# Finer-grained start of the channel phase: the first token block loaded in quarters, the norm gain on its own semaphore, and hand-offs of the normalised activations in pairs of k-tiles

A Trainium2 kernel in raw Bass, reviewed for correctness before it was run.

## The reference

~~~python
import math
import jax, jax.numpy as jnp
from jax import lax
import numpy as np
D_MODEL = 1024
BATCH = 1
SEQ = 2048
DEPTH = 1
D_MIX = 2 * D_MODEL
S5_WIDTH = D_MIX // 4
S5_GROUP = 16
S5_GROUPS = S5_WIDTH // S5_GROUP
S5_STATE = 64
S5_DT_MIN = 1e-3
S5_DT_MAX = 1e-1
SSD_HEADDIM = 64
SSD_WIDTH = 3 * D_MIX // 8
SSD_HEADS = SSD_WIDTH // SSD_HEADDIM
SSD_GROUPS = 2
SSD_STATE = 128
SSD_CONV = 4
SSD_CHUNK = 128
SSD_XBC = SSD_WIDTH + 2 * SSD_GROUPS * SSD_STATE
MLSTM_WIDTH = D_MIX - S5_WIDTH - SSD_WIDTH
MLSTM_HEADS = 6
MLSTM_VDIM = MLSTM_WIDTH // MLSTM_HEADS
MLSTM_QKDIM = MLSTM_VDIM // 2
MLSTM_QK = MLSTM_HEADS * MLSTM_QKDIM
MLSTM_CONV = 4
MLSTM_CHUNK = 64
D_FF = ((8 * D_MODEL // 3 + 255) // 256) * 256
NORM_EPS = 1e-6
IN_SPLIT_SIZES = (S5_WIDTH, SSD_WIDTH, SSD_XBC, SSD_HEADS, 2 * MLSTM_QK, MLSTM_WIDTH,
                  MLSTM_HEADS, MLSTM_HEADS, MLSTM_WIDTH)
D_IN = sum(IN_SPLIT_SIZES)
kernel_name = "hybrid_s5_ssd_mlstm_parallel_heads"
def _f32(a):
    return a.astype(jnp.float32)
def rmsnorm(x, g):
    xf = _f32(x)
    y = xf * lax.rsqrt(jnp.mean(xf * xf, axis=-1, keepdims=True) + NORM_EPS) * _f32(g)
    return y.astype(x.dtype)
def causal_conv(x, w, b):
    k = w.shape[0]
    y = lax.conv_general_dilated(x, w[:, None, :], window_strides=(1,), padding=[(k - 1, 0)],
                                 dimension_numbers=('NWC', 'WIO', 'NWC'),
                                 feature_group_count=x.shape[-1])
    return y + b
def s5_mixer(u, lam_re, lam_im, log_step, b_re, b_im, c_re, c_im, d_skip, w_glu, b_glu):
    bsz, seq, _ = u.shape
    ug = u.reshape(bsz, seq, S5_GROUPS, S5_GROUP)
    step = jnp.exp(log_step)[:, None]
    mag = jnp.exp(lam_re * step)
    ang = lam_im * step
    a_re = mag * jnp.cos(ang)
    a_im = mag * jnp.sin(ang)
    den = lam_re * lam_re + lam_im * lam_im
    nr = a_re - 1.0
    f_re = (nr * lam_re + a_im * lam_im) / den
    f_im = (a_im * lam_re - nr * lam_im) / den
    bb_re = f_re[..., None] * b_re - f_im[..., None] * b_im
    bb_im = f_re[..., None] * b_im + f_im[..., None] * b_re
    bu_re = jnp.einsum('blgh,gph->lbgp', ug, bb_re)
    bu_im = jnp.einsum('blgh,gph->lbgp', ug, bb_im)
    shp = (seq, 1, S5_GROUPS, S5_STATE)
    ar_t = jnp.broadcast_to(a_re[None, None], shp)
    ai_t = jnp.broadcast_to(a_im[None, None], shp)
    def combine(left, right):
        ar_l, ai_l, br_l, bi_l = left
        ar_r, ai_r, br_r, bi_r = right
        ar = ar_r * ar_l - ai_r * ai_l
        ai = ar_r * ai_l + ai_r * ar_l
        br = ar_r * br_l - ai_r * bi_l + br_r
        bi = ar_r * bi_l + ai_r * br_l + bi_r
        return ar, ai, br, bi
    _, _, s_re, s_im = lax.associative_scan(combine, (ar_t, ai_t, bu_re, bu_im), axis=0)
    y = jnp.einsum('lbgp,ghp->blgh', s_re, c_re) - jnp.einsum('lbgp,ghp->blgh', s_im, c_im)
    y = (y + d_skip * ug).reshape(bsz, seq, S5_WIDTH)
    g = jax.nn.gelu(y)
    return g * jax.nn.sigmoid(g @ w_glu + b_glu)
def ssd_mixer(z, xbc, dt_raw, conv_w, conv_b, dt_bias, a_log, d_skip, norm_g):
    bsz, seq, _ = z.shape
    hpg = SSD_HEADS // SSD_GROUPS
    q = SSD_CHUNK
    nc = seq // q
    xbc = jax.nn.silu(causal_conv(xbc, conv_w, conv_b))
    xs, bm, cm = jnp.split(xbc, [SSD_WIDTH, SSD_WIDTH + SSD_GROUPS * SSD_STATE], axis=-1)
    dt = jax.nn.softplus(dt_raw + dt_bias)
    a = -jnp.exp(a_log).reshape(SSD_GROUPS, hpg)
    x = xs.reshape(bsz, nc, q, SSD_GROUPS, hpg, SSD_HEADDIM)
    bm = bm.reshape(bsz, nc, q, SSD_GROUPS, SSD_STATE)
    cm = cm.reshape(bsz, nc, q, SSD_GROUPS, SSD_STATE)
    dtc = dt.reshape(bsz, nc, q, SSD_GROUPS, hpg)
    xdt = x * dtc[..., None]
    acs = jnp.cumsum(dtc * a, axis=2)
    causal = jnp.tril(jnp.ones((q, q), dtype=bool))
    seg = acs[:, :, :, None] - acs[:, :, None]
    decay = jnp.exp(jnp.where(causal[:, :, None, None], seg, -jnp.inf))
    cb = jnp.einsum('bclgn,bcsgn->bclsg', cm, bm)
    y_diag = jnp.einsum('bclsg,bclsgj,bcsgjp->bclgjp', cb, decay, xdt)
    decay_end = jnp.exp(acs[:, :, -1:] - acs)
    states = jnp.einsum('bcsgn,bcsgj,bcsgjp->bcgjpn', bm, decay_end, xdt)
    chunk_decay = jnp.exp(acs[:, :, -1])
    def step(h, inp):
        st, dec = inp
        return h * dec[..., None, None] + st, h
    h0 = jnp.zeros((bsz, SSD_GROUPS, hpg, SSD_HEADDIM, SSD_STATE), xdt.dtype)
    _, h_prev = lax.scan(step, h0, (jnp.moveaxis(states, 1, 0), jnp.moveaxis(chunk_decay, 1, 0)))
    h_prev = jnp.moveaxis(h_prev, 0, 1)
    y_off = jnp.einsum('bclgn,bcgjpn,bclgj->bclgjp', cm, h_prev, jnp.exp(acs))
    y = y_diag + y_off + x * d_skip.reshape(SSD_GROUPS, hpg)[..., None]
    y = y.reshape(bsz, seq, SSD_WIDTH) * jax.nn.silu(z)
    y = rmsnorm(y.reshape(bsz, seq, SSD_GROUPS, SSD_WIDTH // SSD_GROUPS),
                norm_g.reshape(SSD_GROUPS, SSD_WIDTH // SSD_GROUPS))
    return y.reshape(bsz, seq, SSD_WIDTH)
def mlstm_mixer(qk, v, i_raw, f_raw, o_raw, conv_w, conv_b, b_i, b_f):
    bsz, seq, _ = v.shape
    hh, dk, dv, t = MLSTM_HEADS, MLSTM_QKDIM, MLSTM_VDIM, MLSTM_CHUNK
    nc = seq // t
    qk = jax.nn.silu(causal_conv(qk, conv_w, conv_b))
    q, k = jnp.split(qk, [MLSTM_QK], axis=-1)
    q = q.reshape(bsz, nc, t, hh, dk)
    k = k.reshape(bsz, nc, t, hh, dk) * (dk ** -0.5)
    v = v.reshape(bsz, nc, t, hh, dv)
    log_i = (i_raw + b_i).reshape(bsz, nc, t, hh)
    log_f = jax.nn.log_sigmoid(f_raw + b_f).reshape(bsz, nc, t, hh)
    bcum = jnp.cumsum(log_f, axis=2)
    causal = jnp.tril(jnp.ones((t, t), dtype=bool))
    dmat = bcum[:, :, :, None, :] - bcum[:, :, None, :, :] + log_i[:, :, None, :, :]
    dmat = jnp.where(causal[:, :, None], dmat, -jnp.inf)
    w_end = bcum[:, :, -1:, :] - bcum + log_i
    a_loc = jnp.max(w_end, axis=2)
    e_end = jnp.exp(w_end - a_loc[:, :, None])
    c_loc = jnp.einsum('bcsh,bcshk,bcshv->bchkv', e_end, k, v)
    n_loc = jnp.einsum('bcsh,bcshk->bchk', e_end, k)
    g_chunk = bcum[:, :, -1]
    def step(carry, inp):
        c_st, n_st, m_st = carry
        c_l, n_l, a_l, g = inp
        m_new = jnp.maximum(g + m_st, a_l)
        s_old = jnp.exp(g + m_st - m_new)
        s_new = jnp.exp(a_l - m_new)
        c_new = s_old[..., None, None] * c_st + s_new[..., None, None] * c_l
        n_new = s_old[..., None] * n_st + s_new[..., None] * n_l
        return (c_new, n_new, m_new), (c_st, n_st, m_st)
    init = (jnp.zeros((bsz, hh, dk, dv), v.dtype), jnp.zeros((bsz, hh, dk), v.dtype),
            jnp.zeros((bsz, hh), v.dtype))
    xs = (jnp.moveaxis(c_loc, 1, 0), jnp.moveaxis(n_loc, 1, 0),
          jnp.moveaxis(a_loc, 1, 0), jnp.moveaxis(g_chunk, 1, 0))
    _, (c_prev, n_prev, m_prev) = lax.scan(step, init, xs)
    c_prev = jnp.moveaxis(c_prev, 0, 1)
    n_prev = jnp.moveaxis(n_prev, 0, 1)
    m_prev = jnp.moveaxis(m_prev, 0, 1)
    w_inter = bcum + m_prev[:, :, None, :]
    m_row = jnp.maximum(w_inter, jnp.max(dmat, axis=3))
    s_inter = jnp.exp(w_inter - m_row)
    p = jnp.exp(dmat - m_row[:, :, :, None, :])
    qk_s = jnp.einsum('bcthk,bcshk->bctsh', q, k) * p
    num = (jnp.einsum('bctsh,bcshv->bcthv', qk_s, v)
           + s_inter[..., None] * jnp.einsum('bcthk,bchkv->bcthv', q, c_prev))
    den = jnp.sum(qk_s, axis=3) + s_inter * jnp.einsum('bcthk,bchk->bcth', q, n_prev)
    den = jnp.maximum(jnp.abs(den), jnp.exp(-m_row))
    h = (num / den[..., None]).reshape(bsz, seq, MLSTM_WIDTH)
    return jax.nn.sigmoid(o_raw) * h
def hybrid_layer(x, norm_pre_mix, w_in, s5_lambda_re, s5_lambda_im, s5_log_step, s5_b_re, s5_b_im,
                 s5_c_re, s5_c_im, s5_d, s5_w_glu, s5_b_glu, ssd_conv_w, ssd_conv_b, ssd_dt_bias,
                 ssd_a_log, ssd_d, ssd_norm, mlstm_conv_w, mlstm_conv_b, mlstm_b_i, mlstm_b_f,
                 w_out, norm_post_mix, norm_pre_ffn, w_gate, w_up, w_down, norm_post_ffn):
    h = rmsnorm(x, norm_pre_mix)
    proj = _f32(h @ w_in)
    offs = list(np.cumsum(IN_SPLIT_SIZES)[:-1])
    u, z, xbc, dt_raw, qk, v, i_raw, f_raw, o_raw = jnp.split(proj, [int(o) for o in offs], axis=-1)
    y_a = s5_mixer(u, _f32(s5_lambda_re), _f32(s5_lambda_im), _f32(s5_log_step), _f32(s5_b_re),
                   _f32(s5_b_im), _f32(s5_c_re), _f32(s5_c_im), _f32(s5_d), _f32(s5_w_glu), _f32(s5_b_glu))
    y_b = ssd_mixer(z, xbc, dt_raw, _f32(ssd_conv_w), _f32(ssd_conv_b), _f32(ssd_dt_bias),
                    _f32(ssd_a_log), _f32(ssd_d), _f32(ssd_norm))
    y_c = mlstm_mixer(qk, v, i_raw, f_raw, o_raw, _f32(mlstm_conv_w), _f32(mlstm_conv_b),
                      _f32(mlstm_b_i), _f32(mlstm_b_f))
    mix = jnp.concatenate([y_a, y_b, y_c], axis=-1).astype(x.dtype) @ w_out
    x = x + rmsnorm(mix, norm_post_mix)
    h = rmsnorm(x, norm_pre_ffn)
    ff = (jax.nn.silu(h @ w_gate) * (h @ w_up)) @ w_down
    return x + rmsnorm(ff, norm_post_ffn)
def setup_inputs(seed: int = 0) -> dict:
    key = jax.random.key(seed)
    ks = iter(jax.random.split(key, 32))
    nrm = lambda shape, s: jax.random.normal(next(ks), shape, jnp.float32) * s
    gain = lambda shape: 1.0 + nrm(shape, 0.02)
    L_ = DEPTH
    n_idx = jnp.arange(S5_STATE, dtype=jnp.float32)
    log_dt_ssd = jax.random.uniform(next(ks), (L_, SSD_HEADS), jnp.float32,
                                    math.log(1e-3), math.log(1e-1))
    dt_ssd = jnp.exp(log_dt_ssd)
    return {
        "x": nrm((BATCH, SEQ, D_MODEL), 1.0),
        "norm_pre_mix": gain((L_, D_MODEL)),
        "w_in": nrm((L_, D_MODEL, D_IN), D_MODEL ** -0.5),
        "s5_lambda_re": -0.5 + nrm((L_, S5_GROUPS, S5_STATE), 0.01),
        "s5_lambda_im": jnp.pi * n_idx + nrm((L_, S5_GROUPS, S5_STATE), 0.01),
        "s5_log_step": jax.random.uniform(next(ks), (L_, S5_GROUPS), jnp.float32,
                                          math.log(S5_DT_MIN), math.log(S5_DT_MAX)),
        "s5_b_re": nrm((L_, S5_GROUPS, S5_STATE, S5_GROUP), (2 * S5_GROUP) ** -0.5),
        "s5_b_im": nrm((L_, S5_GROUPS, S5_STATE, S5_GROUP), (2 * S5_GROUP) ** -0.5),
        "s5_c_re": nrm((L_, S5_GROUPS, S5_GROUP, S5_STATE), (2 * S5_STATE) ** -0.5),
        "s5_c_im": nrm((L_, S5_GROUPS, S5_GROUP, S5_STATE), (2 * S5_STATE) ** -0.5),
        "s5_d": nrm((L_, S5_GROUPS, S5_GROUP), 1.0),
        "s5_w_glu": nrm((L_, S5_WIDTH, S5_WIDTH), S5_WIDTH ** -0.5),
        "s5_b_glu": nrm((L_, S5_WIDTH), 0.01),
        "ssd_conv_w": nrm((L_, SSD_CONV, SSD_XBC), SSD_CONV ** -0.5),
        "ssd_conv_b": nrm((L_, SSD_XBC), 0.01),
        "ssd_dt_bias": dt_ssd + jnp.log(-jnp.expm1(-dt_ssd)),
        "ssd_a_log": jnp.log(jax.random.uniform(next(ks), (L_, SSD_HEADS), jnp.float32, 1.0, 16.0)),
        "ssd_d": 1.0 + nrm((L_, SSD_HEADS), 0.1),
        "ssd_norm": gain((L_, SSD_WIDTH)),
        "mlstm_conv_w": nrm((L_, MLSTM_CONV, 2 * MLSTM_QK), MLSTM_CONV ** -0.5),
        "mlstm_conv_b": nrm((L_, 2 * MLSTM_QK), 0.01),
        "mlstm_b_i": nrm((L_, MLSTM_HEADS), 0.1),
        "mlstm_b_f": jnp.linspace(3.0, 6.0, MLSTM_HEADS, dtype=jnp.float32) + nrm((L_, MLSTM_HEADS), 0.1),
        "w_out": nrm((L_, D_MIX, D_MODEL), D_MIX ** -0.5),
        "norm_post_mix": gain((L_, D_MODEL)),
        "norm_pre_ffn": gain((L_, D_MODEL)),
        "w_gate": nrm((L_, D_MODEL, D_FF), D_MODEL ** -0.5),
        "w_up": nrm((L_, D_MODEL, D_FF), D_MODEL ** -0.5),
        "w_down": nrm((L_, D_FF, D_MODEL), D_FF ** -0.5),
        "norm_post_ffn": gain((L_, D_MODEL)),
    }
def reference(x, norm_pre_mix, w_in, s5_lambda_re, s5_lambda_im, s5_log_step, s5_b_re, s5_b_im,
              s5_c_re, s5_c_im, s5_d, s5_w_glu, s5_b_glu, ssd_conv_w, ssd_conv_b, ssd_dt_bias,
              ssd_a_log, ssd_d, ssd_norm, mlstm_conv_w, mlstm_conv_b, mlstm_b_i, mlstm_b_f,
              w_out, norm_post_mix, norm_pre_ffn, w_gate, w_up, w_down, norm_post_ffn):
    for l in range(DEPTH):
        x = hybrid_layer(x, norm_pre_mix[l], w_in[l], s5_lambda_re[l], s5_lambda_im[l], s5_log_step[l],
                         s5_b_re[l], s5_b_im[l], s5_c_re[l], s5_c_im[l], s5_d[l], s5_w_glu[l],
                         s5_b_glu[l], ssd_conv_w[l], ssd_conv_b[l], ssd_dt_bias[l], ssd_a_log[l],
                         ssd_d[l], ssd_norm[l], mlstm_conv_w[l], mlstm_conv_b[l], mlstm_b_i[l],
                         mlstm_b_f[l], w_out[l], norm_post_mix[l], norm_pre_ffn[l], w_gate[l],
                         w_up[l], w_down[l], norm_post_ffn[l])
    return x
_drawn_inputs = setup_inputs
def setup_inputs(seed=0):
    import zlib
    import numpy as np
    out = dict(_drawn_inputs(seed))
    spreads = {}
    factors = {'s5_lambda_re': 64.0,
     's5_lambda_im': 30.904,
     's5_log_step': 31.352,
     's5_b_re': 43.368,
     's5_b_im': 43.56,
     's5_c_re': 43.048,
     's5_c_im': 43.312,
     's5_b_glu': 64.0,
     'ssd_conv_b': 5.16,
     'ssd_norm': 3.878,
     'mlstm_conv_b': 30.948,
     'mlstm_b_i': 64.0,
     'norm_post_mix': 3.47,
     'norm_pre_ffn': 3.367,
     'norm_post_ffn': 18.262}
    for name, (base, spread) in spreads.items():
        noise = np.random.default_rng([zlib.crc32(name.encode()), seed]).standard_normal(out[name].shape)
        drawn = base * np.exp(spread * noise) if base else spread * noise
        out[name] = __import__('jax').numpy.asarray(drawn.astype(out[name].dtype))
    for name, factor in factors.items():
        out[name] = (out[name] * factor).astype(out[name].dtype)
    return out
~~~

## The kernel before

This version passed the check below.

Parts that the change does not touch are left out, as marked.

~~~python
import math
from contextlib import ExitStack
import concourse.bass as bass
import numpy as np
from concourse import mybir
F32 = mybir.dt.float32
F32R = mybir.dt.float32r
ALU = mybir.AluOpType
ACT = mybir.ActivationFunctionType
ds = bass.ds
P = 128
T, D = 2048, 1024
KD = D // P
TT = T // P
NB = 512
BLK = T // NB
EPS = 1e-6
TINY = 1e-37
S5W, S5G, S5H, S5P = 512, 32, 16, 64
XW, HS, HD, NG, NS = 768, 12, 64, 2, 128
VW, HM, DK, DV = 768, 6, 64, 128
DMIX = 2048
FF = 2816
FT = FF // P
UT, CT, CTT = 4, 16, 12
CH0 = 6
J = 8
NCH = T // J
QT = NB // P
def scope(nc, ctx):
# ... lines 31 to 36 left out
    def sb(name, shape, dt=F32):
        return ctx.enter_context(nc.sbuf_tensor(name, shape, dt))
    def ps(name, shape, dt=F32):
        return ctx.enter_context(nc.psum_tensor(name, shape, dt))
    def sem(name):
        sems.append(nc.alloc_semaphore(name=name))
# ... lines 43 to 63 left out
Q = S5G // 2
TWO_PI = 2 * math.pi
TURN = (6.28125, float(np.float32(TWO_PI - 6.28125)), float(TWO_PI - 6.28125 - np.float32(TWO_PI - 6.28125)))
MAGIC = 1.5 * 2.0 ** 23
PADK = (2 * J - 1) * S5H
JH = J * S5H
TAB_AT, WT_AT, CA_AT = 0, 2 * NCH, 2 * NCH + 2 * P
REC = CA_AT + 2 * (J + 1) * S5H
EIGHTHS = Q // 2
def phase_channels(nc, x_t, gain_pre, w_chan, conv_w, conv_b, ident, lam_re, lam_im, log_step, b_re, b_im, c_re, c_im, skip,
                   h_hi, h_lo, u_dram, conv_dram, tok_dram, rec_dram, kern_dram, gate_rows, rho):
    TILES = UT + 1 + CT
    GATE, FIRST = UT, UT + 1
    RING = 4
# ... lines 78 to 81 left out
    with ExitStack() as ctx:
# ... lines 83 to 86 left out
        arena, rstd = sb("c_arena", [P, 18 * NB - 4 * PADK + NB]), sb("c_rstd", [P, 2, NB])
        xs = arena[:, 0:12 * NB].rearrange("p (s k t) -> p s k t", s=3, t=NB)
        sq = arena[:, 12 * NB:16 * NB].rearrange("p (s k t) -> p s k t", s=2, t=NB)
        conv = arena[:, 0:RING * NB].rearrange("p (s t) -> p s t", t=NB)
# ... lines 91 to 100 left out
        ca = cut(4 * (J + 1) * S5H).rearrange("p (q r m) -> p q r m", q=2, r=2)
        tab = cut(4 * NCH).rearrange("p (q r c) -> p q r c", q=2, r=2)
        wt = cut(NB)
        kern = rstd[0:S5H].rearrange("h b t -> h (b t)")[:, 0:4 * PADK].rearrange("h (g m) -> h g m", g=4)
        small = sb("c_small", [P, 18, Q])
        (lre, lim, lst, stp, mag, ang, turns, red_s, red_c, sin, cos, t0, t1, t2, t3, f_re, f_im, den) = (
            small[:, i] for i in range(18))
        pow_re, pow_im = sb("c_pow_re", [P, Q, J + 1]), sb("c_pow_im", [P, Q, J + 1])
        rev_re, rev_im = sb("c_rev_re", [P, Q, J]), sb("c_rev_im", [P, Q, J])
        skip_sb, diag_sb = sb("c_skip", [S5H, S5G]), sb("c_diag", [S5H, 4, S5H])
        cw, cb, gain, ident_sb = sb("c_cw", [P, CT, 4]), sb("c_cb", [P, CT]), sb("c_gain", [P, KD]), sb("c_ident", [P, P])
        ones, eps, zeros = sb("c_ones", [P, P]), sb("c_eps", [P, 1]), sb("c_zeros", [P, 3])
        banks, tr_banks = ps("c_banks", [P, RING, NB]), ps("c_tr_banks", [P, 2, NB])
        wt_bank, odd_bank = ps("c_wt_bank", [P, NB]), ps("c_odd_bank", [S5H, NB])
        k_banks = [bank[0:S5H, 0:2 * P].rearrange("h (q m) -> h q m", q=2) for bank in (wt_bank, odd_bank)]
        const_in, set_ok, act_chain, dve_chain = (sem("c_" + s) for s in ("const_in", "set_ok", "act_chain", "dve_chain"))
        x_in = [sem("c_x_in%d" % i) for i in range(2 * BLK)]
        w_in, lam_in, s5_in = sem("c_w_in"), sem("c_lam_in"), sem("c_s5_in")
        step_ok, expo_ok, mag_ok, angle_ok, trig_ok = (
            sem("c_" + s) for s in ("step_ok", "expo_ok", "mag_ok", "angle_ok", "trig_ok"))
        w_ok, wt_tr, wt_ok, ca_ok, k_mm, kern_ok, tab_ok = (
            sem("c_" + s) for s in ("w_ok", "wt_tr", "wt_ok", "ca_ok", "k_mm", "kern_ok", "tab_ok"))
        wt_sent, ca_sent, kern_sent, tab_sent = (sem("c_" + s) for s in ("wt_sent", "ca_sent", "kern_sent", "tab_sent"))
        sq_ok, ones_mm, rstd_ok, hraw_ok, hhi_ok, hlo_ok = (
            sem("c_" + s) for s in ("sq_ok", "ones_mm", "rstd_ok", "hraw_ok", "hhi_ok", "hlo_ok"))
        whi_ok, wlo_ok, mm_ok, evac_ok, acc_ok, silu_ok, tr_ok, tok_ok = (
            sem("c_" + s) for s in ("whi_ok", "wlo_ok", "mm_ok", "evac_ok", "acc_ok", "silu_ok", "tr_ok", "tok_ok"))
        u_sent = tuple(sem("c_u_sent%d" % b) for b in range(RING))
        conv_sent = tuple(sem("c_conv_sent%d" % b) for b in range(RING))
        tok_sent = (sem("c_tok_sent0"), sem("c_tok_sent1"))
        block = ctx.enter_context(nc.Block())
        @block.sync
        def _(sp):
            def load_x(i):
                if i >= 3:
                    sp.wait_ge(hlo_ok, i - 2)
                sp.dma_start(xs[:, i % 3], x_t[i // 2, :, i % 2 * KD // 2:(i % 2 + 1) * KD // 2, :]).then_inc(x_in[i], 16)
            def load_w(n):
                if n >= 1:
# ... lines 140 to 144 left out
                sp.dma_start(rec_dram[2 * e:2 * e + 2, :, at:at + width].rearrange("q p m -> p q m"), part).then_inc(sent, 16)
            def send_kern(e):
                sp.wait_ge(kern_ok, e + 1)
                for j in range(J):
                    window = slice((J - 1 - j) * S5H, (2 * J - 1 - j) * S5H)
                    sp.dma_start(kern_dram[4 * e:4 * e + 4].rearrange("g (h j) m -> j h g m", j=J)[j], kern[:, :, window]
                                 ).then_inc(kern_sent, 16)
            def setup(c):
                e, s = divmod(c, 8)
                if s == 5 and e < EIGHTHS:
                    send_record(e, WT_AT, wt.rearrange("p (q m) -> p q m", q=2), wt_sent, wt_ok)
                    send_record(e, CA_AT, ca.rearrange("p q r m -> p q (r m)"), ca_sent, ca_ok)
                elif s == 0 and e >= 1:
                    send_record(e - 1, TAB_AT, tab.rearrange("p q r c -> p q (r c)"), tab_sent, tab_ok)
                    send_kern(e - 1)
            load_x(0)
            load_x(1)
            load_w(0)
            sp.dma_start(gain[:], gain_pre).then_inc(const_in, 16)
            for dst, src in ((lre, lam_re), (lim, lam_im), (lst, log_step)):
                sp.dma_start(dst, src).then_inc(lam_in, 16)
            load_x(2)
            load_w(1)
            for dst, src in ((cw, conv_w), (cb, conv_b), (ident_sb, ident)):
                sp.dma_start(dst[:], src).then_inc(const_in, 16)
            load_x(3)
            load_x(4)
            load_w(2)
            load_x(5)
            def send_u(n, q):
                p = piece(n, q)
                sp.wait_ge(evac_ok, p + 1)
                sp.dma_start(u_dram[n * P:(n + 1) * P, :, q * NB // J:(q + 1) * NB // J],
                             row[:, p % RING, 0:NB].rearrange("p (j c) -> p j c", j=J)).then_inc(u_sent[p % RING], 16)
# ... lines 179 to 189 left out
            for q in range(BLK):
                send_u(0, q)
                send_u(1, q)
                if q == 0:
                    load_x(6)
                    load_x(7)
            sp.wait_ge(hlo_ok, 2 * BLK)
            for dst, src in ((br, b_re), (bi, b_im), (cr, c_re), (ci, c_im), (skip_sb[:], skip)):
# ... lines 198 to 216 left out
            sp.wait_ge(kern_sent, 16 * J * EIGHTHS)
            for b in range(RING):
                sp.wait_ge(u_sent[b], 16 * UT * BLK // RING)
                sp.wait_ge(conv_sent[b], 16 * (CT - CH0) * BLK // RING)
            for b in range(2):
                sp.wait_ge(tok_sent[b], 16 * CTT * BLK // 2)
        @block.scalar
        def _(act):
            chain = Chain(act, act_chain)
            def upper(n):
                act.wait_ge(w_in, 16 * (n + 1))
                if n >= 2:
                    act.wait_ge(mm_ok, done(n - 2))
                nc.scalar.activation(w_hi[:, n % 2], w_raw[:], ACT.Copy).then_inc(whi_ok, 1)
            def squares(i):
                act.wait_ge(x_in[i], 16)
                for s in (2 * i, 2 * i + 1):
                    if s >= 2:
                        act.wait_ge(ones_mm, s - 1)
                    nc.scalar.activation(sq[:, s % 2], xs[:, i % 3, s % 2 * 2:s % 2 * 2 + 2], ACT.Square).then_inc(sq_ok, 1)
            def roots(q):
                act.wait_ge(ones_mm, 4 * q + 4)
                chain(nc.scalar.activation(rstd[:, q % 2], tr_banks[:, q % 2, :], ACT.Ln, scale=1.0 / D, bias=eps[:]))
                nc.scalar.activation(rstd[:, q % 2], rstd[:, q % 2], ACT.Exp, scale=-0.5).then_inc(rstd_ok, 1)
            def upper_h(q, half):
                ks = slice(half * KD // 2, (half + 1) * KD // 2)
                act.wait_ge(hraw_ok, 2 * q + half + 1)
                nc.scalar.activation(h_hi[:, ks, q * NB:(q + 1) * NB], xs[:, (2 * q + half) % 3],
                                     ACT.Copy).then_inc(hhi_ok, 1)
            def evac(n, q):
                p = piece(n, q)
                s = p % RING
                c = p - BLK * FIRST
                act.wait_ge(mm_ok, p + 1)
                if n < UT:
                    if p >= RING:
                        act.wait_ge(u_sent[s], 16 * (p // RING))
                    ins = nc.scalar.activation(row[:, s, 0:NB].rearrange("p (j c) -> p c j", j=J),
                                               banks[:, s, :].rearrange("p (c j) -> p c j", j=J), ACT.Copy)
                elif n == GATE:
                    ins = nc.scalar.activation(gate_rows[:, q * NB:(q + 1) * NB], banks[:, s, :], ACT.Copy)
                else:
                    if c < RING:
                        act.wait_ge(u_sent[s], 16 * UT * BLK // RING)
                    else:
                        act.wait_ge(acc_ok, c - RING + 1)
                    nc.scalar.activation(row[:, s, 0:3], zeros[:] if q == 0 else row[:, (p - 1) % RING, NB:NB + 3], ACT.Copy)
                    ins = nc.scalar.activation(row[:, s, 3:NB + 3], banks[:, s, :], ACT.Copy)
                step(act, ins, evac_ok, p + 1)
            def silu(c):
# ... lines 267 to 272 left out
            def wt_out(e):
                act.wait_ge(wt_tr, e + 1)
                if e >= 1:
                    act.wait_ge(wt_sent, 16 * e)
                nc.scalar.activation(wt, wt_bank[:], ACT.Copy).then_inc(wt_ok, 1)
            nc.scalar.preload_act_table_set("natural_log_exp_and_others")
            squares(0)
# ... lines 280 to 282 left out
            nc.scalar.activation(stp, lst, ACT.Exp).then_inc(step_ok, 1)
            act.wait_ge(set_ok, 1)
            roots(0)
            upper_h(0, 0)
# ... lines 287 to 313 left out
                    if c >= 0 and c % 8 == 3:
                        wt_out(c // 8)
            silu(BLK * CT - 1)
        @block.vector
        def _(dve):
            chain = Chain(dve, dve_chain)
            def lower(n):
                dve.wait_ge(whi_ok, n + 1)
                nc.vector.tensor_tensor(w_lo[:, n % 2], w_raw[:], w_hi[:, n % 2].bitcast(F32), ALU.subtract
                                        ).then_inc(wlo_ok, 1)
            def scaled(q, half):
                dve.wait_ge(rstd_ok, q + 1)
                for k in range(KD // 2):
                    x, at = xs[:, (2 * q + half) % 3, k], half * KD // 2 + k
                    ins = nc.vector.scalar_tensor_tensor(x, x, gain[:, at:at + 1], rstd[:, q % 2], ALU.mult, ALU.mult)
                ins.then_inc(hraw_ok, 1)
            def lower_h(q, half):
                at = (slice(None), slice(half * KD // 2, (half + 1) * KD // 2), slice(q * NB, (q + 1) * NB))
                dve.wait_ge(hhi_ok, 2 * q + half + 1)
                nc.vector.tensor_tensor(h_lo[at], xs[:, (2 * q + half) % 3], h_hi[at].bitcast(F32), ALU.subtract
                                        ).then_inc(hlo_ok, 1)
            def taps(c):
                m, s = c // BLK, c % RING
                dve.wait_ge(evac_ok, BLK * FIRST + c + 1)
                if c >= RING:
                    if m - 1 < CTT:
                        dve.wait_ge(tr_ok, c - RING + 1)
                    if m - 1 >= CH0:
                        dve.wait_ge(conv_sent[s], 16 * (m - CH0))
                chain(nc.vector.tensor_scalar(conv[:, s], row[:, s, 3:NB + 3], cw[:, m, 3:4], cb[:, m:m + 1], ALU.mult,
                                              ALU.add))
                for k in (2, 1, 0):
                    ins = nc.vector.scalar_tensor_tensor(conv[:, s], row[:, s, k:NB + k], cw[:, m, k:k + 1], conv[:, s],
                                                         ALU.mult, ALU.add)
# ... lines 348 to 437 left out
            def setup(c):
                e, s = divmod(c, 8)
                qs = slice(2 * e, 2 * e + 2)
                if s == 1:
                    if e >= 1:
# ... lines 443 to 475 left out
                    dve.wait_ge(k_mm, e + 1)
                    if e >= 1:
                        dve.wait_ge(kern_sent, 16 * J * e)
                    for g in range(2):
                        chain(nc.vector.tensor_copy(kern.rearrange("h (q g) m -> h g q m", g=2)[:, g, :, (J - 1) * S5H:],
                                                    k_banks[g]))
                    chain(tt(diag_sb[:], ident_sb[0:S5H, 0:S5H].unsqueeze(1).to_broadcast([S5H, 4, S5H]),
                             skip_sb[:, 4 * e:4 * e + 4].unsqueeze(2).to_broadcast([S5H, 4, S5H]), mul))
                    lag = kern[:, :, (J - 1) * S5H:J * S5H]
                    tt(lag, lag, diag_sb[:], add).then_inc(kern_ok, 1)
            nc.vector.memset(zeros[:], 0.0)
            nc.vector.memset(eps[:], EPS)
            nc.vector.memset(ones[:], 1.0).then_inc(set_ok, 1)
            lower(0)
            exponent()
            dve.wait_ge(const_in, 64)
            for q in range(BLK):
                for half in range(2):
                    scaled(q, half)
                for half in range(2):
                    lower_h(q, half)
                if q == 0:
                    lower(1)
            lower(2)
            angles()
            for n in range(2, TILES):
                for q in range(BLK):
                    c = BLK * (n - FIRST) + q
                    if q == 0 and n + 1 < TILES:
                        lower(n + 1)
                    if q == 0 and n == 2:
                        powers()
                        inputs()
# ... lines 509 to 516 left out
        def _(pe):
            def sums(q):
                if q >= 2:
                    pe.wait_ge(rstd_ok, q - 1)
                for s in range(4):
                    pe.wait_ge(sq_ok, 4 * q + s + 1)
                    for k in range(2):
                        last = nc.tensor.matmul(tr_banks[:, q % 2, :], ones[:], sq[:, s % 2, k, :],
                                                start=s == 0 and k == 0, stop=s == 3 and k == 1)
                    last.then_inc(ones_mm, 1)
            def first_products(q):
                p = piece(0, q)
                if p >= RING:
                    pe.wait_ge(evac_ok, p - RING + 1)
                bank, cols = banks[:, p % RING, :], slice(q * NB, (q + 1) * NB)
                for k in range(KD):
                    if k % (KD // 2) == 0:
                        pe.wait_ge(hhi_ok, 2 * q + k // (KD // 2) + 1)
                    for w in (w_hi, w_lo):
                        nc.tensor.matmul(bank, w[:, 0, k, :], h_hi[:, k, cols], start=k == 0 and w is w_hi, stop=False)
                for k in range(KD):
                    if k % (KD // 2) == 0:
                        pe.wait_ge(hlo_ok, 2 * q + k // (KD // 2) + 1)
                    last = nc.tensor.matmul(bank, w_hi[:, 0, k, :], h_lo[:, k, cols], start=False, stop=k == KD - 1)
                last.then_inc(mm_ok, 1)
            def products(n, q):
                p = piece(n, q)
                if q == 0:
                    pe.wait_ge(wlo_ok, n + 1)
                if p >= RING:
                    pe.wait_ge(evac_ok, p - RING + 1)
                for k in range(KD):
                    for j, (w, h) in enumerate(((w_hi, h_hi), (w_hi, h_lo), (w_lo, h_hi))):
                        last = nc.tensor.matmul(banks[:, p % RING, :], w[:, n % 2, k, :], h[:, k, q * NB:(q + 1) * NB],
                                                start=k == 0 and j == 0, stop=k == KD - 1 and j == 2)
# ... lines 552 to 561 left out
            def setup(c):
# ... lines 563 to 573 left out
                elif s == 5:
                    pe.wait_ge(ca_ok, e + 1)
                    pe.wait_ge(wt_ok, e + 1)
                    for g in range(2):
                        lanes = slice(g * S5P, (g + 1) * S5P)
                        for q in range(2):
                            for r, b_in in enumerate((bbr, bbi)):
                                last = nc.tensor.matmul(k_banks[g][:, q, :],
                                                        b_in[lanes, 2 * e + q, :], ca[lanes, q, r, 0:J * S5H],
                                                        start=r == 0, stop=r == 1)
                    last.then_inc(k_mm, 1)
            pe.wait_ge(set_ok, 1)
            sums(0)
            pe.wait_ge(wlo_ok, 1)
            for q in range(BLK):
                first_products(q)
                if q + 1 < BLK:
                    sums(q + 1)
                products(1, q)
            pe.wait_ge(const_in, 64)
            for n in range(2, TILES):
                for q in range(BLK):
                    products(n, q)
                    c = BLK * (n - FIRST) + q
                    if c >= 2:
                        transposes(c - 2)
                    if c >= 0:
                        setup(c)
ROWS = 64
FR, IR = 32, 64
NBC = HS + HM
UNITS_T = 9
GROUPS_T = 5
SLOTS = BLK * UNITS_T * 4
def phase_tokens(nc, w_tok, h_hi, h_lo, gate_rows, rho, rec_dram, kern_dram, u_dram, g_dram, gate_bias, gate_sign, gate_log, ident,
                 w_glu, b_glu, tokmaj_dram, rows_dram, decay_dram, tokc_dram, yhi_dram, ylo_dram):
    UNITS = BLK * UNITS_T
    QT = NB // P
    WIDTH = (NB, NB, NB, NB, NB // 2)
    PARTS = (((ACT.Silu, 0, 0, NB),),
             ((ACT.Silu, 0, NB, NB // 2), (ACT.Copy, NB // 2, XW + VW + NB, NB // 2)),
             ((ACT.Copy, 0, XW + VW, NB),),
             ((ACT.Sigmoid, 0, XW, NB),),
             ((ACT.Sigmoid, 0, XW + NB, NB // 2),))
    GATE_STEP = 9
    S5_SLOT, S5_STEP = 40, 3
    GLU_SLOT, GLU_STEP = 98, 12
    CH = NB // P
    with ExitStack() as ctx:
# ... lines 623 to 640 left out
        kern = at(2 * REC, 4 * P).rearrange("p (b g m) -> p b g m", b=2, g=2)
        xs = at(2624, 2 * NB).rearrange("p (b g c) -> p b g c", b=2, g=2)
        prod = at(3648, 4 * NCH).rearrange("p (r c) -> p r c", r=4)
        rot = at(4672, 2 * NCH).rearrange("p (r c) -> p r c", r=2)
# ... lines 645 to 656 left out
        out_sent = (sem("t_out_sent0"), sem("t_out_sent1"))
        const_in, dve_chain, act_chain = sem("t_const_in"), sem("t_dve_chain"), sem("t_act_chain")
        neg_a_ok, abs_ok, exp_ok, one_plus_ok, ln_ok, args_ok, factors_ok, cols_ok, tr_ok, tokc_ok = (
            sem("t_" + s) for s in ("neg_a_ok", "abs_ok", "exp_ok", "one_plus_ok", "ln_ok", "args_ok", "factors_ok", "cols_ok",
# ... lines 661 to 667 left out
        block = ctx.enter_context(nc.Block())
        f, s_ = slice(FR, FR + HM), slice(0, HS)
        def chunks(a):
            return a.rearrange("p (c t) -> p c t", t=P)
# ... lines 672 to 692 left out
        def _(sp):
            def load(unit, half):
                cols = slice(half * 2 * NB, (half + 1) * 2 * NB)
                if unit:
                    sp.wait_ge(wlo_ok, 2 * (unit - 1) + half + 1)
# ... lines 698 to 721 left out
            def load_glu():
                sp.wait_ge(out_mm, Q)
                sp.dma_start(wg, w_glu).then_inc(wg_in, 16)
            def load_g(b, ks):
                if b == 0:
                    sp.wait_ge(y_sent, 16 * J * Q)
                else:
                    sp.wait_ge(glu_mm, UT * b)
                    sp.wait_ge(y_ok, UT * (b - 1) + ks[-1] + 1)
                for k in ks:
                    sp.dma_start(g[:, k].rearrange("p (j c) -> p j c", j=J),
# ... lines 733 to 742 left out
            for dst, src in ((bias[:], gate_bias), (sign[:], gate_sign), (alog[:], gate_log), (ident_sb[:], ident), (bg[:], b_glu)):
                sp.dma_start(dst, src).then_inc(const_in, 16)
            load(1, 0)
            load(1, 1)
# ... lines 747 to 800 left out
        def _(act):
            chain = Chain(act, act_chain)
            def upper(unit, half):
                cols = slice(half * 2 * NB, (half + 1) * 2 * NB)
                act.wait_ge(raw_in[half], 16 * (unit + 1))
                if unit >= 2:
                    finished(act, unit - 2)
                nc.scalar.activation(w_hi[:, unit % 2, cols], raw[:, cols], ACT.Copy).then_inc(whi_ok, 1)
            def evac(e):
                act.wait_ge(tile_mm, e + 1)
# ... lines 811 to 815 left out
            def gates(slot):
# ... lines 817 to 819 left out
                if r == 0:
                    if c == 0:
                        act.wait_ge(const_in, 80)
                        nc.scalar.activation(neg_a[:], alog[:], ACT.Exp).then_inc(neg_a_ok, 1)
                    act.wait_ge(abs_ok, c + 1)
# ... lines 825 to 837 left out
                elif r == 8:
# ... lines 839 to 841 left out
                    for half in range(2):
                        nc.scalar.activation(tokc[:, half * NB:(half + 1) * NB], side[:, half, :], ACT.Copy).then_inc(tokc_ok, 1)
            def gelu(q):
                act.wait_ge(out_mm, q + 1)
# ... lines 846 to 848 left out
            def glu_gate(n):
# ... lines 850 to 855 left out
                if n:
                    act.wait_ge(part_sent, 32 * n)
                nc.scalar.activation(y_hi.bitcast(F32R), y, ACT.Copy).then_inc(yhi_ok, 1)
            upper(0, 0)
            upper(0, 1)
# ... lines 861 to 876 left out
        def _(dve):
# ... lines 878 to 885 left out
            def gates(slot):
# ... lines 887 to 890 left out
                if r == 0:
                    if c == 0:
                        dve.wait_ge(const_in, 80)
                        chain(nc.vector.memset(mask, 1.0))
                        chain(nc.vector.memset(chunks(mask)[:, :, 0:1], 0.0))
# ... lines 896 to 990 left out
        def _(pe):
            def products(unit, t):
# ... lines 993 to 999 left out
                for k in range(ks):
                    if t == 0 and k % (ks // 2) == 0:
                        pe.wait_ge(wlo_ok, 2 * unit + k // (ks // 2) + 1)
                    cols = slice(k * width, (k + 1) * width)
                    for j, (h, w) in enumerate(((h_hi, w_hi), (h_lo, w_hi), (h_hi, w_lo))):
# ... lines 1005 to 1010 left out
            def gates(slot):
                c, r = divmod(slot, GATE_STEP)
                if c >= BLK or r != 8:
                    return
                pe.wait_ge(const_in, 80)
                pe.wait_ge(cols_ok, c + 1)
                if c:
# ... lines 1018 to 1073 left out
B_T, C_T, K_T, Q_T = (0, 1), (2, 6), 3, 7
X_C, B_C, K_C = 0, XW, XW + NG * NS + NS
HG = HS // NG
GW = HG * HD
HP = HM // 2
DA = DV + 1
NT = (XW + VW) // P
LOADS = 4
MH = 3
MASKED = (12, 15, 0, 3, 6, 9)
KM = DMIX // P
WG, WM = 4, 2
GK = XW // P
def phase_mixers(nc, tokc_dram, gate_rows, rows_dram, decay_dram, conv_dram, tok_dram, tokmaj_dram, ssd_skip, norm_gain, ident,
                 w_out, yhi_dram, ylo_dram, first_dram):
    w_tiles = w_out.rearrange("(k p) m -> p k m", p=P)
    with ExitStack() as ctx:
# ... lines 1091 to 1139 left out
        def _(sp):
            for dst, src in ((skip[:], ssd_skip.partition_broadcast(P)), (gain[:], norm_gain),
                             (ident_sb[:], ident), (tok_cols[:].rearrange("p c k r -> p (c k r)"),
                                                    tokc_dram.rearrange("p b n -> p (b n)")),
                             (decay[:].rearrange("p h c -> p (h c)"),
                              decay_dram[0:HS].rearrange("h c -> (h c)").partition_broadcast(P))):
                sp.dma_start(dst, src).then_inc(const_in, 16)
            for e in range(2):
                sp.dma_start(decay_m[e * DK:(e + 1) * DK],
                             decay_dram[HS:NBC].rearrange("(i e) c -> e i c", e=2)[e].partition_broadcast(DK)
                             ).then_inc(const_in, 16)
            for c in range(TT):
                b, tok = c % 2, slice(c * P, (c + 1) * P)
# ... lines 1153 to 1172 left out
        def _(act):
# ... lines 1174 to 1207 left out
            def upper_y(c, n):
# ... lines 1209 to 1212 left out
                nc.scalar.activation(y_hi[:, c % 2, 4 * n:4 * n + 4, :].rearrange("p a t -> p (a t)"), tr_bank[:],
                                     ACT.Copy).then_inc(yhi_ok, 1)
            def send_y(c):
                act.wait_ge(yhi_ok, 3 * (c + 1))
# ... lines 1217 to 1225 left out
            nc.scalar.preload_act_table_set("natural_log_exp_and_others")
            act.wait_ge(const_in, 16 * 7)
            exponentials(0, HS, NBC)
            exponentials(0, 0, HG)
# ... lines 1230 to 1257 left out
        def _(pool):
# ... lines 1259 to 1261 left out
            step(pool, nc.gpsimd.memset(va[:, :, :, DV:DA], 1.0), set_ok, 1)
            pool.wait_ge(const_in, 16 * 7)
            def masked(c):
                pool.wait_ge(bc_in[c % 2], (c // 2 + 1) * 16)
# ... lines 1266 to 1288 left out
        def _(dve):
# ... lines 1290 to 1310 left out
            dve.sem_inc(c_ok, 1)
            dve.wait_ge(const_in, 16 * 7)
            dve.wait_ge(set_ok, 1)
            for c in range(TT + 1):
                b = c % 2
# ... lines 1316 to 1382 left out
        def _(pe):
            mm = nc.tensor.matmul
            pe.wait_ge(const_in, 16 * 7)
            def project(c, first, last):
                if c < 0:
# ... lines 1388 to 1479 left out
def phase_out(nc, x, w_out, norm_gain, gain_mix, gain_ffn, ident, yhi_dram, ylo_dram, first_dram, x1_dram, hq_dram):
    x_tiles = x[0].rearrange("(n p) d -> n p d", p=P)
    w_tiles = w_out.rearrange("(k p) m -> p k m", p=P)
    with ExitStack() as ctx:
        sb, ps, sem = scope(nc, ctx)
        GROUPS = KM // WG + 1
# ... lines 1486 to 1509 left out
        def _(sp):
# ... lines 1511 to 1524 left out
            for dst, src in ((gain_row[:], gain_mix.partition_broadcast(P)), (gain_col[:], gain_ffn), (ident_sb[:], ident)):
                sp.dma_start(dst, src).then_inc(const_in, 16)
            load_w(2)
            load_w(3)
# ... lines 1529 to 1532 left out
        def _(pool):
            def load(n):
                if n >= 2:
                    pool.wait_ge(x1_ok, n - 1)
                tok = slice(n * P, (n + 1) * P)
                pool.dma_start(xt[:, n % 2], x_tiles[n]).then_inc(x_in[n % 2], 16)
                pool.dma_start(first[:, n % 2], first_dram[tok, :]).then_inc(x_in[n % 2], 16)
            load(0)
            load(1)
# ... lines 1542 to 1563 left out
        def _(act):
# ... lines 1565 to 1607 left out
            for g in range(GROUPS):
                upper(g)
            act.wait_ge(const_in, 48)
            for n in range(TT):
                statistics(n)
                scaled(n)
        @block.vector
        def _(dve):
# ... lines 1616 to 1630 left out
            for g in range(GROUPS):
# ... lines 1632 to 1639 left out
                ins.then_inc(wlo_ok, 1)
            dve.wait_ge(const_in, 48)
            for n in range(TT):
                b = n % 2
                dve.wait_ge(mm_ok, n + 1)
                dve.wait_ge(x_in[b], 32 * (n // 2 + 1))
                step(dve, tt(work[:, 0:NB], first[:, b], banks[:, b, 0, :], ALU.add), sum_ok, n + 1)
                dve.wait_ge(ssq_ok, n + 1)
# ... lines 1648 to 1666 left out
        def _(pe):
# ... lines 1668 to 1688 left out
            products(0)
            pe.wait_ge(const_in, 48)
            for n in range(1, TT):
                products(n)
                transposes(n - 1)
            transposes(TT - 1)
FU = FT // 2
STEPS = 7
UPS = 2 * FU
H_OF = (0, 1, 4, 3, 5, 2, 6)
S_OF = (4, 0, 1, 3, 2, 6, 5)
W_RING, RAW_RING, D_RING, S_RING, X_RING = 3, 6, 12, 8, 8
DSTEPS = STEPS * FU
T_OF = (None, 0, 2, None, 1, None, 3)
QUAD_UNITS = tuple(range(1, FU - 1)) + (FU + 1, FU + 2)
ENDING = (0, 1, 2, 3, 4, 5, 6, 7, 8, 9, 10, 12, 11, 13, 14, 15)
def phase_ffn(nc, w_gu, w_dn, gain_post, hq_dram, sop_dram, top_dram, x1_dram, out):
    out_tiles = out[0].rearrange("(n p) d -> n p d", p=P)
    HALF = 2 * NB
    with ExitStack() as ctx:
        _, ps, sem = scope(nc, ctx)
        stat = ctx.enter_context(nc.sbuf_tensor("f_stat", [P, 6, TT], F32))
        with ExitStack() as upper_ctx:
            def up_sb(name, shape, dt=F32):
                return upper_ctx.enter_context(nc.sbuf_tensor(name, shape, dt))
# ... lines 1714 to 1717 left out
        def sb(name, shape, dt=F32):
            return ctx.enter_context(nc.sbuf_tensor(name, shape, dt))
# ... lines 1720 to 1724 left out
        BX, BY, BZ, BW = (banks[:, 2 * i:2 * i + 2, :] for i in range(4))
# ... lines 1726 to 1845 left out
        def _(pool):
            def load(n):
                if n >= X_RING:
                    pool.wait_ge(sent[n % X_RING], 16)
                pool.dma_start(x1[:, n % X_RING], x1_dram[n * P:(n + 1) * P, :]).then_inc(x_in[n % X_RING], 16)
            pool.wait_ge(a_ok, 8 * UPS)
            for slot in range(STEPS):
                pool.wait_ge(a_sent[slot], 16 * UPS)
            for n in range(X_RING):
                load(n)
            pool.dma_start(gain_row[:], gain_post.partition_broadcast(P)).then_inc(const_in, 16)
            for at, f in enumerate(ENDING[:-1]):
                pool.wait_ge(res_ok, at + 1)
# ... lines 1859 to 1864 left out
        def _(act):
            chain = Chain(act, act_chain)
            def upper_h(b, s):
                for half in range(2):
# ... lines 1869 to 1872 left out
                    nc.scalar.activation(bop[:, s, 0, 2 * half:2 * half + 2, :].rearrange("p k t -> p (k t)"), part, ACT.Copy
                                         ).then_inc(hhi_ok, 1)
            def upper_w(t):
                n, s = divmod(t, STEPS)
# ... lines 1877 to 1886 left out
                if t >= W_RING:
                    act.wait_ge(mm_ok, t - W_RING + 1)
                nc.scalar.activation(w_op[:, t % W_RING, 0], src, ACT.Copy).then_inc(whi_ok, 1)
            def evict(t):
                n, s = divmod(t, STEPS)
# ... lines 1892 to 1897 left out
                elif slot >= 2:
                    act.wait_ge(hlo_ok, 10)
                nc.scalar.activation(snap[:, slot], bank, ACT.Copy).then_inc(snap_ok, 1)
            def silu(t):
                n, s = divmod(t, STEPS)
# ... lines 1903 to 1907 left out
            def upper_d(d):
# ... lines 1909 to 1914 left out
                act.wait_ge(d_in[d % S_RING], 32 * (d // S_RING + 1))
                nc.scalar.activation(d_op[:, d % D_RING, 0:2], d_raw[:, d % S_RING], ACT.Copy).then_inc(dhi_ok, 1)
            def evict_d(p, g):
                b, i = divmod(p, STEPS)
                act.wait_ge(dmm_ok, FU * (p + 1))
                if b and g == 0:
                    act.wait_ge(res_ok, 2 * QT * b - (QT if i == 0 else 0))
                nc.scalar.activation((c11, c22)[i][:, g], banks[:, p % 2 * QT + g, :], ACT.Copy).then_inc(aev_ok, 1)
            def first_half(f):
                b, late, g = f // (2 * QT), f // QT % 2, f % QT
# ... lines 1925 to 1976 left out
        def _(dve):
            chain = Chain(dve, dve_chain)
            tt, stt, sub, add = nc.vector.tensor_tensor, nc.vector.scalar_tensor_tensor, ALU.subtract, ALU.add
            def lower_h(b, s):
                for half in range(2):
                    part, _, _ = staging(b, s, half)
                    dve.wait_ge(hhi_ok, 2 * (STEPS * b + s) + half + 1)
                    ks = slice(2 * half, 2 * half + 2)
                    tt(bop[:, s, 1, ks, :].rearrange("p k t -> p (k t)"), part,
                       bop[:, s, 0, ks, :].rearrange("p k t -> p (k t)").bitcast(F32), sub).then_inc(hlo_ok, 1)
            def lower_w(t):
                n, s = divmod(t, STEPS)
# ... lines 1989 to 2072 left out
            def finish(f):
                late, g, at = f // QT % 2, f % QT, ENDING.index(f)
                left, right = ((c11, c12), (u, c22))[late]
                dve.wait_ge(const_in, 16)
                dve.wait_ge(rstd_ok, at + 1)
                chain(stt(work[:, 0:NB], left[:, g], stat[:, 4, f:f + 1], gain_row[:, 0:NB], ALU.mult, ALU.mult))
                chain(stt(work[:, NB:D], right[:, g], stat[:, 4, f:f + 1], gain_row[:, NB:D], ALU.mult, ALU.mult))
                dve.wait_ge(x_in[f % X_RING], 16 * (f // X_RING + 1))
                step(dve, tt(x1[:, f % X_RING], work[:], x1[:, f % X_RING], add), res_ok, at + 1)
            lower_h(0, 0)
# ... lines 2083 to 2196 left out
def layer(nc, x, x_t, w_chan, w_tok, conv_w, conv_b, gate_bias, gate_sign, gate_log, ident, gain_pre,
          lam_re, lam_im, log_step, s5_b_re, s5_b_im, s5_c_re, s5_c_im, s5_skip, w_glu, b_glu,
          ssd_skip, norm_gain, w_out, gain_mix, gain_ffn, w_gu, w_dn, gain_post, out):
    def dram(name, shape):
        return nc.dram_tensor(name, shape, F32).ap()
# ... lines 2202 to 2210 left out
    with ExitStack() as gates:
        gate_rows = gates.enter_context(nc.sbuf_tensor("gate_rows", [P, T], F32))
# ... lines 2213 to 2287 left out
def kernel(**inputs):
# ... lines 2289 to 2293 left out
    args = {name: nc.dram_tensor("in_" + name, a.shape, F32, kind="ExternalInput").ap() for name, a in arrays.items()}
    out = nc.dram_tensor("out_x", [1, T, D], F32, kind="ExternalOutput").ap()
# ... lines 2296 to 2299 left out
~~~

## The change

The change shortens the start of `phase_channels`. The first 512-token block of x arrives as four DMAs with a semaphore each, so the squares for the norm can begin after a quarter of the block. The gain gets its own semaphore, so scaling of the first block no longer waits for the convolution constants and the identity. The scale, round and first-product pipeline between VectorE, ScalarE and TensorE now hands over two k-tiles at a time instead of four.

~~~diff
--- before.py
+++ after.py
@@ -112,9 +112,11 @@
         ones, eps, zeros = sb("c_ones", [P, P]), sb("c_eps", [P, 1]), sb("c_zeros", [P, 3])
         banks, tr_banks = ps("c_banks", [P, RING, NB]), ps("c_tr_banks", [P, 2, NB])
         wt_bank, odd_bank = ps("c_wt_bank", [P, NB]), ps("c_odd_bank", [S5H, NB])
         k_banks = [bank[0:S5H, 0:2 * P].rearrange("h (q m) -> h q m", q=2) for bank in (wt_bank, odd_bank)]
-        const_in, set_ok, act_chain, dve_chain = (sem("c_" + s) for s in ("const_in", "set_ok", "act_chain", "dve_chain"))
+        const_in, gain_in, set_ok, act_chain, dve_chain = (
+            sem("c_" + s) for s in ("const_in", "gain_in", "set_ok", "act_chain", "dve_chain"))
+        x_first = [sem("c_x_first%d" % i) for i in range(4)]
         x_in = [sem("c_x_in%d" % i) for i in range(2 * BLK)]
         w_in, lam_in, s5_in = sem("c_w_in"), sem("c_lam_in"), sem("c_s5_in")
         step_ok, expo_ok, mag_ok, angle_ok, trig_ok = (
             sem("c_" + s) for s in ("step_ok", "expo_ok", "mag_ok", "angle_ok", "trig_ok"))
@@ -156,12 +158,12 @@
                     send_record(e, CA_AT, ca.rearrange("p q r m -> p q (r m)"), ca_sent, ca_ok)
                 elif s == 0 and e >= 1:
                     send_record(e - 1, TAB_AT, tab.rearrange("p q r c -> p q (r c)"), tab_sent, tab_ok)
                     send_kern(e - 1)
-            load_x(0)
-            load_x(1)
+            for i in range(4):
+                sp.dma_start(xs[:, i // 2, i % 2 * 2:i % 2 * 2 + 2], x_t[0, :, 2 * i:2 * i + 2, :]).then_inc(x_first[i], 16)
             load_w(0)
-            sp.dma_start(gain[:], gain_pre).then_inc(const_in, 16)
+            sp.dma_start(gain[:], gain_pre).then_inc(gain_in, 16)
             for dst, src in ((lre, lam_re), (lim, lam_im), (lst, log_step)):
                 sp.dma_start(dst, src).then_inc(lam_in, 16)
             load_x(2)
             load_w(1)
@@ -228,22 +230,26 @@
                 if n >= 2:
                     act.wait_ge(mm_ok, done(n - 2))
                 nc.scalar.activation(w_hi[:, n % 2], w_raw[:], ACT.Copy).then_inc(whi_ok, 1)
             def squares(i):
-                act.wait_ge(x_in[i], 16)
+                if i >= 2:
+                    act.wait_ge(x_in[i], 16)
                 for s in (2 * i, 2 * i + 1):
+                    if i < 2:
+                        act.wait_ge(x_first[s], 16)
                     if s >= 2:
                         act.wait_ge(ones_mm, s - 1)
                     nc.scalar.activation(sq[:, s % 2], xs[:, i % 3, s % 2 * 2:s % 2 * 2 + 2], ACT.Square).then_inc(sq_ok, 1)
             def roots(q):
                 act.wait_ge(ones_mm, 4 * q + 4)
                 chain(nc.scalar.activation(rstd[:, q % 2], tr_banks[:, q % 2, :], ACT.Ln, scale=1.0 / D, bias=eps[:]))
                 nc.scalar.activation(rstd[:, q % 2], rstd[:, q % 2], ACT.Exp, scale=-0.5).then_inc(rstd_ok, 1)
             def upper_h(q, half):
-                ks = slice(half * KD // 2, (half + 1) * KD // 2)
-                act.wait_ge(hraw_ok, 2 * q + half + 1)
-                nc.scalar.activation(h_hi[:, ks, q * NB:(q + 1) * NB], xs[:, (2 * q + half) % 3],
-                                     ACT.Copy).then_inc(hhi_ok, 1)
+                for k in range(0, KD // 2, 2):
+                    at = half * KD // 2 + k
+                    act.wait_ge(hraw_ok, KD // 2 * q + at // 2 + 1)
+                    nc.scalar.activation(h_hi[:, at:at + 2, q * NB:(q + 1) * NB], xs[:, (2 * q + half) % 3, k:k + 2],
+                                         ACT.Copy).then_inc(hhi_ok, 1)
             def evac(n, q):
                 p = piece(n, q)
                 s = p % RING
                 c = p - BLK * FIRST
@@ -325,12 +331,13 @@
                 dve.wait_ge(rstd_ok, q + 1)
                 for k in range(KD // 2):
                     x, at = xs[:, (2 * q + half) % 3, k], half * KD // 2 + k
                     ins = nc.vector.scalar_tensor_tensor(x, x, gain[:, at:at + 1], rstd[:, q % 2], ALU.mult, ALU.mult)
-                ins.then_inc(hraw_ok, 1)
+                    if k % 2:
+                        ins.then_inc(hraw_ok, 1)
             def lower_h(q, half):
                 at = (slice(None), slice(half * KD // 2, (half + 1) * KD // 2), slice(q * NB, (q + 1) * NB))
-                dve.wait_ge(hhi_ok, 2 * q + half + 1)
+                dve.wait_ge(hhi_ok, KD // 2 * q + KD // 4 * (half + 1))
                 nc.vector.tensor_tensor(h_lo[at], xs[:, (2 * q + half) % 3], h_hi[at].bitcast(F32), ALU.subtract
                                         ).then_inc(hlo_ok, 1)
             def taps(c):
                 m, s = c // BLK, c % RING
@@ -487,10 +494,14 @@
             nc.vector.memset(eps[:], EPS)
             nc.vector.memset(ones[:], 1.0).then_inc(set_ok, 1)
             lower(0)
             exponent()
-            dve.wait_ge(const_in, 64)
+            dve.wait_ge(gain_in, 16)
+            for i in range(4):
+                dve.wait_ge(x_first[i], 16)
             for q in range(BLK):
+                if q == 1:
+                    dve.wait_ge(const_in, 48)
                 for half in range(2):
                     scaled(q, half)
                 for half in range(2):
                     lower_h(q, half)
@@ -529,10 +540,10 @@
                 if p >= RING:
                     pe.wait_ge(evac_ok, p - RING + 1)
                 bank, cols = banks[:, p % RING, :], slice(q * NB, (q + 1) * NB)
                 for k in range(KD):
-                    if k % (KD // 2) == 0:
-                        pe.wait_ge(hhi_ok, 2 * q + k // (KD // 2) + 1)
+                    if k % 2 == 0:
+                        pe.wait_ge(hhi_ok, KD // 2 * q + k // 2 + 1)
                     for w in (w_hi, w_lo):
                         nc.tensor.matmul(bank, w[:, 0, k, :], h_hi[:, k, cols], start=k == 0 and w is w_hi, stop=False)
                 for k in range(KD):
                     if k % (KD // 2) == 0:
@@ -589,9 +600,9 @@
                 first_products(q)
                 if q + 1 < BLK:
                     sums(q + 1)
                 products(1, q)
-            pe.wait_ge(const_in, 64)
+            pe.wait_ge(const_in, 48)
             for n in range(2, TILES):
                 for q in range(BLK):
                     products(n, q)
                     c = BLK * (n - FIRST) + q
~~~

## The check

The check is the build for the chip, then a run in the instruction-level simulator with its race detector on. The run must end, and the outputs must be finite and agree with the reference within bounds. The ways it can end:

A. it passes
B. a data race: two accesses to the same memory (SBUF, PSUM or DRAM) that nothing orders, a PSUM bank conflict among them
C. a semaphore race: a wait that different increments can meet, or an increment or clear that is not ordered with a wait and can change what the wait sees
D. deadlock or hang: instructions wait on each other for ever, whether the build finds the cycle, the simulator stops, or the run times out
E. NaN or inf turns up in an output or on the way
F. wrong values: finite, but they differ from the reference by more than the check allows
G. a read of memory that was never written or still holds another tile's data, or an access out of bounds
H. the build refuses the kernel: no space, an operand or instruction that the hardware rules do not allow, or a check of the builder such as low-precision accumulation
I. the chip stops the program with an error

## The review, before the run

Constants: KD = 8, KD//2 = 4, BLK = 4, and xs is a ring of three slots of four k-tiles.

**First loads.** DMA i writes `xs[:, i // 2, i % 2 * 2:i % 2 * 2 + 2]` from k-tiles 2i and 2i+1 of `x_t[0]`. The four cover slot 0 (k 0-3) and slot 1 (k 4-7), as `load_x(0)` and `load_x(1)` did. `squares(i)` for i < 2 reads sub-block s of slot i after `x_first[s]`. For s = 0..3 that is exactly the region DMA s wrote. Each semaphore receives a single 16, so no partial count can satisfy a wait. `x_in[0]` and `x_in[1]` now get no increments. Their visible waiter is guarded by `if i >= 2`, and `x_in[2..7]` are still fed by `load_x`.

**VectorE against those DMAs.** `scaled` overwrites xs in place after `rstd_ok`, which already follows all four squares through `ones_mm`. The explicit `x_first` waits add a direct edge and cannot block, because these DMAs depend on nothing.

**hraw_ok.** `scaled` increments at k = 1 and k = 3, so twice per half and four times per q. `upper_h` waits for 4q + at//2 + 1 with at = 0, 2, 4, 6, giving 4q+1 to 4q+4. Each value corresponds to the pair being read. The k = 0 and k = 2 writes are covered by the later increment in VectorE's in-order queue. The old code relied on the same property over four instructions.

**hhi_ok.** ScalarE now increments four times per q.
- `lower_h` waits for 4q + 2(half+1), that is 4q+2 and 4q+4, so both pairs of the half are written.
- `first_products` waits at even k for 4q + k//2 + 1, that is 4q+1 to 4q+4.
- `products(1, q)` and later tiles follow `first_products(q)` on TensorE, so they inherit these waits and the `hlo_ok` waits.

**Slot reuse.** `load_x(i)` waits `hlo_ok, i - 2`, and `lower_h` still increments once per half. `load_x(3)` overwrites slot 0 after `hlo_ok` 1. That follows `hhi_ok` 2, so both ScalarE reads of slot 0 have finished. The `hlo_ok, 2 * BLK` wait before the aliased S5 inputs load still means 8.

**rstd reuse.** `roots(q + 2)` rewrites the half that `scaled(q)` read. The second `upper_h(q, 1)` instruction waits for 4q+4, which is the last VectorE read for q. The protection is the same as before.

**Constants.** The gain DMA alone feeds `gain_in`, awaited at 16 before its only user. `const_in` now has three DMAs and both waits became 48. VectorE waits at q == 1, before `taps` uses cw and cb and before the diagonal uses ident. TensorE waits before the n >= 2 loop with its transposes.

**Deadlock.** The `const_in` DMAs sit behind `load_w(1)` and ahead of `load_x(3)`. `load_w(1)` should need no more than weight tile 0 being consumed, and `lower(0)` runs earlier on VectorE. The q == 1 wait therefore asks for nothing later than itself. `load_x(3)` and `load_x(4)` need `hlo_ok` 1 and 2, both produced at q = 0.

**Shapes and numerics.** `upper_h` copies [P, 2, NB] to [P, 2, NB]. The arithmetic and matmul order are unchanged, as are the `start` flags and PSUM banks.

**Resources.** There are five more semaphores, about 60 in this phase against the 256 on the core that the Trainium skill's overview gives, of which some are reserved. The `sems` list suggests that `scope` releases them per phase, but that code is not visible.

**Least trust.** The re-scaled counts of `hraw_ok` and `hhi_ok` deserve the least. A wait in the unshown lines still on the old scale would pass too early and give a race. Every visible producer and consumer was converted consistently, and the functions that naturally use these semaphores are all visible.

A 91%, B 3%, C 1%, D 2%, E 0.5%, F 1%, G 0.5%, H 1%, I 0%.

Forecast: A

## The result

The version passed the check. It also gave the right result on a Trainium2 chip.

## Which parts matter

Each of these was run through the same check:

- the change without its part at lines 160 to 163 (from `load_x(0)`) of the kernel before: deadlocked ("DeadlockException: Deadlock detected! / simulate(): machine quiescent with 41 timeline(s) still parked — deadlock: /   core 0 I-1171: parked on SemWait { wait: SyncWait { sync_type: semaphore, id: 142, ant_name: Some("c_whi_ok"), wait_mode: sem_ge_imm, wait_value: Some(1), wait_reg: None }, receive_overhead_ns: 7 }")
- the change without its part at lines 232 to 245 (from `act.wait_ge(x_in[i], 16)`) of the kernel before: deadlocked ("DeadlockException: Deadlock detected! / simulate(): machine quiescent with 41 timeline(s) still parked — deadlock: /   core 0 I-1155: parked on SemWait { wait: SyncWait { sync_type: semaphore, id: 142, ant_name: Some("c_whi_ok"), wait_mode: sem_ge_imm, wait_value: Some(1), wait_reg: None }, receive_overhead_ns: 7 }")
- the change without its part at lines 329 to 332 (from `ins.then_inc(hraw_ok, 1)`) of the kernel before: failed with a data race ("RaceCondition: Single-core race (core 0) / WRITE(h_hi) without proper synchronization with prior op READ(h_hi) which is DVE instruction #14, but this WRITE is only synchronized with DVE instructions through #13. / Prior Instruction I-1192 : DVE TensorTensor wait:S[c_hhi_ok]>=1 out=[dt.float32r@h_lo_set:[[16384, 128], [2048, 4], [1, 512]]] in=[dt.float32@c_arena_set:[[8768, 128], [1, 2048]], dt.float32@h_hi_set:[[16384, 128], [2048, 4], [1, 512]]] op=AluOpType.subtract  update:S[c_hlo_ok]++1")

## Why

The change replaces coarse hand-offs with finer ones, so each producer's count and its consumers' thresholds had to move together. They did. Three runs with a part left out bear on some of this.

**First block of x.** Four DMAs write `xs[:, i // 2, i % 2 * 2:i % 2 * 2 + 2]`, and each raises its own `x_first[i]` by 16. `squares(0)` and `squares(1)` read sub-block s after `act.wait_ge(x_first[s], 16)`, which is the region DMA s wrote.

- With lines 160 to 163 restored, nothing raises `x_first`, so ScalarE stops in `squares(0)`. `gain_in` would not be raised either. The run deadlocked.
- With lines 232 to 245 restored, `squares(0)` waits for `x_in[0]`, which no DMA raises any more. The run deadlocked. These lines also hold the old `upper_h`, which ScalarE did not reach.

Both tool messages show a wait for `c_whi_ok` at 1. On VectorE, `lower(0)` holds that wait before `scaled`. On ScalarE, `upper(0)` is the raiser. Its call is among lines left out, but a ScalarE stopped in `squares(0)`, with `upper(0)` behind it, gives this message. The parked wait is therefore a consequence, not the missing increment itself.

**h_hi between ScalarE and VectorE.** `scaled` now increments `hraw_ok` at k = 1 and k = 3. `upper_h` waits 4q+1 to 4q+4, and `lower_h` waits `hhi_ok` at 4q+2 and 4q+4.

The run with lines 329 to 332 restored shows why. `lower_h` then waited 2q + half + 1, and `scaled` raised `hraw_ok` once per half. The message names a VectorE instruction waiting for `c_hhi_ok` at 1, which only q = 0, half = 0 gives. It reads four k-tiles, but `hhi_ok` 1 covers only k = 0 and 1. ScalarE's copy of k = 2 and 3 waits `hraw_ok` 2. On the old scale that is raised by `scaled(0, 1)`, just ahead of this `lower_h`. The write is thus ordered behind VectorE's instruction #13 and not behind the read in #14, as the message says.

**h_hi into TensorE.** `first_products` waits 4q + k//2 + 1 at even k, one threshold per pair copied. On the old scale it would start k = 2 and 3 of q = 0 after one increment, before their copy must be done (not run). `products(1, q)` follows in the same queue and has its data.

**xs reuse.** `load_x(i)` waits `hlo_ok, i - 2`. `hlo_ok` still rises once per half, and `lower_h` raises it only after both ScalarE pair copies of that half. These thresholds rightly stayed unscaled.

**Constants.** The gain DMA alone raises `gain_in`. Three DMAs remain on `const_in`, a total of 48, and both engines' waits are 48. A wait left at 64 could never be met (not run). Keeping gain on `const_in` with a wait of 16 would let other DMAs' partial counts meet it (not run).

**Not settled.** No run isolates the `upper_h` part, the `first_products` part, either `const_in` part or VectorE's added `x_first` waits. Those last waits look redundant: `rstd_ok` follows the squares through `ones_mm`, and later blocks rely on that path alone.

## On a chip

This version also gave the right result on a Trainium2 chip, so little is left open for the inputs run. A simulator pass alone would leave open how the early DMAs' partial semaphore counts arrive in time. The DMA page of the Trainium skill says a DMA's completion count is made up by engines that finish independently, and here each early x quarter and the gain waits for the full 16 on a semaphore of its own.

## The review in hindsight

The forecast of A was right. The deciding step was converting every count to numbers: "giving 4q+1 to 4q+4. Each value corresponds to the pair being read", and then "4q+2 and 4q+4, so both pairs of the half are written."

The review also placed the risk well. It named the re-scaled counts of `hraw_ok` and `hhi_ok` as least trustworthy and said that a wait in the unshown lines still on the old scale "would pass too early and give a race". The run with lines 329 to 332 restored, which put a shown wait and the `hraw_ok` increments back on the old scale, ended in such a race.

It noted that `x_in[0]` and `x_in[1]` get no increments and that their visible waiter is guarded. The run with lines 232 to 245 restored, where the guard is gone, deadlocked.

One step stayed an assumption: "`load_w(1)` should need no more than weight tile 0 being consumed" rests on lines left out, and the wording says so. The pass shows that it closes no cycle. No real flaw is visible.

## What to carry to other kernels

When a hand-off is split into smaller pieces, list every increment and every wait of its semaphore and recompute each threshold from the new count per trip. A consumer that reads several pieces must wait for all of them; with ScalarE's copies split but `lower_h`'s wait and `scaled`'s increments left on the old scale, the race detector found a write unordered with a read. When a DMA moves to another semaphore, move its waiters and recount the old semaphore's thresholds in the same change, because a wait on the semaphore left behind may never end or may be met by other increments. A deadlock message may show a wait stalled downstream, so trace back to the first wait that nothing raises.
